# A change to a kernel

A Trainium2 kernel in Tile for eight cores. Each change is traced through the code before it is run; then its result is given, and at the end why.

## The inputs

From the reference program:

~~~python
D_MODEL = 2048
BATCH = 1
SEQ = 512
DEPTH = 1
GRID_W = 64
HEAD_DIM = 128
MIX_WIDTH = D_MODEL
NA_WIDTH = MIX_WIDTH // 2
DA_WIDTH = MIX_WIDTH - NA_WIDTH
NA_HEADS = NA_WIDTH // HEAD_DIM
DA_HEADS = DA_WIDTH // HEAD_DIM
DA_QK_DIM = HEAD_DIM // 2
NA_WIN_ROWS_MAX = 8
NA_WIN_COLS = 16
T5_BUCKETS = 32
T5_MAX_DIST = 128
D_FF = -(-8 * D_MODEL // (3 * 256)) * 256
Q_BLOCK = 128
EPS = 1e-6
PROJ_WIDTH = 3 * NA_WIDTH + 2 * DA_HEADS * 2 * DA_QK_DIM + DA_WIDTH
kernel_name = "hybrid_na_diffattn_adaln_block"
_drawn_inputs = setup_float32
def setup_float32(seed: int = 0) -> dict:
    key = jax.random.key(0)
    ks = jax.random.split(key, 20)
    f32 = jnp.float32
    D = D_MODEL
    nrm = lambda k, shape, s: jax.random.normal(k, shape, f32) * s
    return {
        "x": nrm(ks[0], (BATCH, SEQ, D), 1.0),
        "c": nrm(ks[1], (BATCH, D), 1.0),
        "w_ada": nrm(ks[2], (DEPTH, D, 6 * D), 0.5 * D ** -0.5),
        "b_ada": nrm(ks[3], (DEPTH, 6 * D), 0.01),
        "norm1_g": 1.0 + nrm(ks[4], (DEPTH, D), 0.02),
        "w_in": nrm(ks[5], (DEPTH, D, PROJ_WIDTH), D ** -0.5),
        "na_rpb": nrm(ks[6], (DEPTH, NA_HEADS, 2 * NA_WIN_ROWS_MAX - 1, 2 * NA_WIN_COLS - 1), 0.5),
        "na_out_g": 1.0 + nrm(ks[7], (DEPTH, NA_WIDTH), 0.02),
        "da_lambda": nrm(ks[8], (DEPTH, 4, DA_QK_DIM), 0.1),
        "da_subln_g": 1.0 + nrm(ks[9], (DEPTH, HEAD_DIM), 0.02),
        "t5_table": nrm(ks[10], (T5_BUCKETS, DA_HEADS), 0.5),
        "w_out": nrm(ks[11], (DEPTH, MIX_WIDTH, D), MIX_WIDTH ** -0.5),
        "norm2_g": 1.0 + nrm(ks[12], (DEPTH, D), 0.02),
        "w_gate": nrm(ks[13], (DEPTH, D, D_FF), D ** -0.5),
        "w_up": nrm(ks[14], (DEPTH, D, D_FF), D ** -0.5),
        "w_down": nrm(ks[15], (DEPTH, D_FF, D), D_FF ** -0.5),
        "final_g": 1.0 + nrm(ks[16], (D,), 0.02),
    }
def setup_float32(seed=0):
    import zlib
    import numpy as np
    out = dict(_drawn_inputs(seed))
    spreads = {}
    factors = {'b_ada': 3.978,
     'norm1_g': 8.0,
     'na_out_g': 8.0,
     'da_lambda': 5.745,
     'da_subln_g': 8.0,
     't5_table': 2.825,
     'norm2_g': 8.0,
     'final_g': 2.906}
    for name, (base, spread) in spreads.items():
        noise = np.random.default_rng([zlib.crc32(name.encode()), seed]).standard_normal(out[name].shape)
        drawn = base * np.exp(spread * noise) if base else spread * noise
        out[name] = __import__('jax').numpy.asarray(drawn.astype(out[name].dtype))
    for name, factor in factors.items():
        out[name] = (out[name] * factor).astype(out[name].dtype)
    return out
def setup_inputs():
    return {k: jnp.asarray(v).astype(jnp.bfloat16) for k, v in setup_float32(0).items()}
~~~

## The kernel

This version passes the check below. Parts that the changes do not touch are left out, as marked.

~~~python
import concourse.bass as bass
from concourse import mybir
BF = mybir.dt.bfloat16
HF = mybir.dt.float16
F32 = mybir.dt.float32
AF = mybir.ActivationFunctionType
OP = mybir.AluOpType
AX = mybir.AxisListType
EPS = 1e-6
NEG = -1.0e30
ALL = ("core_a", "core_b", "hbm")
T5_STARTS = [(-511, 15), (-90, 14), (-63, 13), (-45, 12), (-31, 11), (-22, 10), (-15, 9), (-11, 8),
             (-7, 7), (-6, 6), (-5, 5), (-4, 4), (-3, 3), (-2, 2), (-1, 1), (0, 0), (1, 17), (2, 18),
             (3, 19), (4, 20), (5, 21), (6, 22), (7, 23), (8, 24), (12, 25), (16, 26), (23, 27),
             (32, 28), (46, 29), (64, 30), (91, 31), (512, -1)]
def input_shard_spec():
    return {
        "na_rpb": (None, ALL, None, None),
        "na_out_g": (None, ALL),
        "t5_table": (None, ALL),
        "w_out": (None, None, ALL),
        "norm2_g": (None, ALL),
        "w_gate": (None, None, ALL),
        "w_up": (None, None, ALL),
        "w_down": (None, None, ALL),
        "final_g": (ALL,),
    }
def kernel(tc, ins, outs):
    nc = tc.nc
    V, S, G, T, Y = nc.vector, nc.scalar, nc.gpsimd, nc.tensor, nc.sync
# ... lines 31 to 33 left out
    def dep(a, b, sync=True):
        if not sync:
            return
        tc.add_manual_dep(a.ins, b.ins.name, mybir.DependencyInfo(
            mybir.DependencyClass.Sync if sync else mybir.DependencyClass.NoSync,
            mybir.DependencyReason.DATA), reason="order")
    queue = []
    def load(dst, src, depth=4, after=None):
        i = Y.dma_start(out=dst, in_=src)
        if len(queue) >= depth:
            dep(i, queue[-depth])
        if after is not None:
            dep(i, after)
        queue.append(i)
        return i
    PEo = tc.manual_schedule()
    with (tc.sbuf_pool(name="sb", bufs=1) as sb,
          tc.psum_pool(name="ps", bufs=1) as ps,
          tc.tile_pool(name="dr", bufs=1, space=bass.MemoryType.DRAM) as dr,
          PEo):
        NB = {"pj": 3, "sc": 2, "tr": 2, "mi": 1}
        def bank(shape, dt, name, tag="mi"):
            return ps.tile(shape, dt, name=name, tag=tag, bufs=NB[tag])
        MA = sb.tile([128, 8, 2], F32, name="MA")
        MB = sb.tile([128, 8, 2], F32, name="MB")
        M2 = sb.tile([128, 8, 4], F32, name="M2")
        ODA = sb.tile([128, 8, 512], BF, name="ODA", tag="r6", bufs=2)
        ONA = sb.tile([128, 8, 512], BF, name="ONA", tag="r6", bufs=2)
        SNA = sb.tile([128, 8, 4], F32, name="SNA")
        X2R = sb.tile([128, 2, 8, 2, 256], BF, name="X2R", tag="r7", bufs=1)
        S2R = sb.tile([128, 2, 8, 2], F32, name="S2R")
        arena = sb.tile([128, 12736], BF, name="arena", tag="r5", bufs=1)
        apos = [0]
        def at(n, dt=HF):
            o = apos[0]
            apos[0] += n
            assert apos[0] <= 12736
            return arena[:, o:o + n].bitcast(dt)
        with tc.collective(replica_groups=cores, sems=14, stream="one",
                           shared_outs=[MA[:], MB[:], M2[:], ODA[:], ONA[:], SNA[:], X2R[:], S2R[:]]) as c1:
            nhalf = sb.tile([128, 1], F32, name="nhalf")
            V.memset(nhalf[:], -0.5)
            def pw(dst, src):
                n = dst.shape[1]
                e = nhalf[:] if n == 1 else nhalf[:].to_broadcast([128, n])
                G.tensor_tensor(out=dst, in0=src, in1=e, op=OP.pow)
            def rsqrt_eps(dst, src, scale=1.0):
                V.tensor_scalar(out=dst, in0=src, scalar1=scale, scalar2=EPS, op0=OP.mult, op1=OP.add)
                pw(dst, dst)
            def gather(cc, k, dst, src, pat="R p f -> S p R f"):
                inc = cc.remote_dma_broadcast_einops(dst, src, remote_sem=cc.sems[k], repeat=pat)
                cc.wait_inc(cc.sems[k], inc, acquire=[dst])
            cg = sb.tile([32, 128], BF, name="cg")
            S.dma_start(out=cg[0:16, :], in_=ins["c"][0].rearrange("(k p) -> k p", p=128))
            S.dma_start(out=cg[16:32, :], in_=ins["norm1_g"][0].rearrange("(k p) -> k p", p=128))
            trow = sb.tile([1, 32], BF, name="trow")
            S.dma_start(out=trow[:], in_=ins["t5_table"][:, :].rearrange("a b -> b a"))
            rp = sb.tile([15, 31], BF, name="rp")
# ... lines 92 to 94 left out
            brow = sb.tile([2, 256], BF, name="brow")
            brow2 = sb.tile([4, 256], BF, name="brow2")
            ad1 = [sb.tile([128, 16, 256], BF, name=f"ad1{s}", tag="r4", bufs=2) for s in range(2)]
            winv = ins["w_in"][0].rearrange("(k p) f -> p k f", p=128)
            SEG = [3072, 4096, 5120, 0, 1024, 2048]
            wi = sb.tile([128, 16, 6, 128], BF, name="wi", tag="r1", bufs=1)
            def load_wi(k0, k1, segs):
                for s in segs:
                    load(wi[:, k0:k1, s, :], winv[:, k0:k1, bass.ds(pid * 128 + SEG[s], 128)])
            def load_ad1(s):
                for h in range(2):
                    load(ad1[s][:, 8 * h:8 * h + 8], wav[:, 8 * h:8 * h + 8, bass.ds(poff + 1024 * s, 256)])
            xa = sb.tile([128, 4, 2048], BF, name="xa", tag="r2", bufs=2)
            xn = sb.tile([128, 4, 2048], HF, name="xn", tag="r2", bufs=2)
# ... lines 109 to 119 left out
            lamt = sb.tile([128, 4, 64], BF, name="lamt")
            Y.dma_start(out=lamt[:].rearrange("p a b -> p (a b)"),
                        in_=ins["da_lambda"][:, :, :].rearrange("o a b -> o (a b)").to_broadcast([128, 256]))
            grow = sb.tile([4, 128], BF, name="grow")
# ... lines 124 to 131 left out
            xo = sb.tile([128, 4, 256], BF, name="xo", tag="xo")
            load(xo[:], xv[:, :, bass.ds(pid * 256, 256)])
            ad2 = [sb.tile([128, 16, 512], BF, name="ad2a", tag="ffa"), sb.tile([128, 16, 256], BF, name="ad2b", tag="ffb")]
            def load_ad2(t, j, s):
                for h in range(2):
                    load(t[:, 8 * h:8 * h + 8, 256 * j:256 * j + 256], wav[:, 8 * h:8 * h + 8, bass.ds(pid * 256 + 2048 * s, 256)])
# ... lines 138 to 140 left out
            onesb = sb.tile([128, 128], BF, name="onesb")
            V.memset(onesb[:], 1.0)
            ident = sb.tile([128, 128], BF, name="ident")
            G.affine_select(out=ident[:], in_=onesb[:], pattern=[[-1, 128]], compare_op=OP.is_equal, fill=0.0,
                            base=0, channel_multiplier=1)
            id16 = sb.tile([128, 128], HF, name="id16")
            V.tensor_copy(out=id16[:], in_=ident[:])
            flip = sb.tile([128, 128], BF, name="flip")
            G.affine_select(out=flip[:], in_=onesb[:], pattern=[[1, 128]], compare_op=OP.is_equal, fill=0.0,
                            base=-127, channel_multiplier=1)
            onef = sb.tile([128, 1], F32, name="onef")
            V.memset(onef[:], 1.0)
            dias = {}
            def spread_a(nm, parts, scale, n):
                sums = sb.tile([128, n], F32, name="su" + nm)
                V.tensor_reduce(out=sums[:], in_=parts, axis=AX.X, op=OP.add)
                rsqrt_eps(sums[:], sums[:], scale=scale)
                dia = sb.tile([128, n, 128], F32, name="di" + nm, tag="dia", bufs=1)
                for i in range(n):
                    V.tensor_scalar(out=dia[:, i], in0=ident[:], scalar1=sums[:, i:i + 1], scalar2=None, op0=OP.mult)
                dias[nm] = dia
            def spread_b(nm, n):
                pb_ = bank([128, n, 128], F32, "pb" + nm, "tr")
                for i in range(n):
                    T.matmul(pb_[:, i], lhsT=onef[:].to_broadcast([128, 128]), rhs=dias[nm][:, i], start=True, stop=True)
                return pb_[:].rearrange("p a b -> p (a b)")
            def colsum(dst, sq_, n):
                for i in range(n):
                    for j in range(len(sq_)):
                        T.matmul(dst[:, i:i + 1], lhsT=sq_[j][:, 128 * i:128 * i + 128], rhs=onesb[:, 0:1],
                                 start=(j == 0), stop=(j == len(sq_) - 1))
            pc = bank([128, 32], BF, "pc")
            T.transpose(pc[:], cg[:], ident[0:32, 0:32])
            ec = sb.tile([128, 16], F32, name="ec")
# ... lines 175 to 177 left out
            cs = sb.tile([128, 16], HF, name="cs")
            V.tensor_tensor(out=cs[:], in0=pc[:, 0:16], in1=ec[:], op=OP.mult)
            gn1 = sb.tile([128, 16], F32, name="gn1")
            V.tensor_copy(out=gn1[:], in_=pc[:, 16:32])
            def gemv(dst, w, c0, br, bs, bh):
                for k in range(16):
                    T.matmul(dst, lhsT=w[:, k, c0:c0 + 128], rhs=cs[:, k:k + 1], start=(k == 0), stop=False)
                T.matmul(dst, lhsT=br[:, 128 * bh:128 * bh + 128], rhs=ident[0:br.shape[0], bs:bs + 1], start=False, stop=True)
            Fr = sb.tile([1, 1024], BF, name="Fr", tag="row", bufs=1)
# ... lines 187 to 189 left out
            PB = sb.tile([15, 48], BF, name="PB")
            V.memset(PB[:], NEG)
            V.tensor_copy(out=PB[:, 15:31], in_=rp[:, 7:23])
            Fd = dr.tile([1, 1024], BF, name="Fd")
            Pd = dr.tile([15, 48], BF, name="Pd")
            EB = dr.tile([16, 15, 32], BF, name="EB")
            EA = dr.tile([2, 8, 15, 16], BF, name="EA")
# ... lines 197 to 199 left out
            BB = at(256, BF)
            BA = at(128, BF)
            pda, rda, eb, ea, fda = Pd[:], ins["na_rpb"][0, 0], EB[:], EA[:], Fd[:]
            def tables(n):
                if n == 0:
                    G.dma_start(out=Fd[:], in_=Fr[:])
                    G.dma_start(out=Pd[:], in_=PB[:])
                    for h in range(2):
                        G.dma_start(out=EA[h], in_=bass.AP(rda.tensor, rda.offset + 8 - 8 * h, [[1, 8], [31, 15], [1, 16]]))
                elif n == 1:
                    G.dma_start(out=W5, in_=bass.AP(fda.tensor, fda.offset, [[1, 128], [1, 896]]))
                    G.dma_start(out=EB[:], in_=bass.AP(pda.tensor, pda.offset, [[1, 16], [48, 15], [1, 32]]))
                    for h in range(2):
                        G.dma_start(out=tA[64 * h:64 * h + 64].rearrange("p a b -> p (a b)"),
                                    in_=bass.AP(ea.tensor, ea.offset + (1 - h) * 8 * 240, [[16, 8], [240, 8], [1, 128]]))
                else:
                    for h in range(2):
                        G.dma_start(out=tB[64 * h:64 * h + 64].rearrange("p a b -> p (a b)"),
                                    in_=bass.AP(eb.tensor, eb.offset + h * 8 * 480, [[32, 8], [480, 8], [1, 256]]))
            a1 = sb.tile([128, 16], F32, name="a1")
            def mod1(s):
                M = (MA, MB)[s]
                pm = bank([128, 2], F32, f"pm{s}")
                for h in range(2):
                    gemv(pm[:, h:h + 1], ad1[s], 128 * h, brow, s, h)
                mp = sb.tile([128, 2], F32, name=f"mp{s}")
                V.tensor_copy(out=mp[:], in_=pm[:])
                gather(c1, s, M[:], mp[:])
            def modulate(s):
                M = (MA, MB)[s]
                V.scalar_tensor_tensor(out=a1[:, 8 * s:8 * s + 8], in0=M[:, 4:8, :].rearrange("p a b -> p (a b)"), scalar=1.0,
                                       in1=gn1[:, 8 * s:8 * s + 8], op0=OP.add, op1=OP.mult)
                for k in range(8):
                    kt = 8 * s + k
                    sh = M[:, k // 2, (k % 2):(k % 2) + 1]
                    if k % 4 == 3:
                        S.activation(xT[:, kt], xT[:, kt], AF.Identity, scale=a1[:, kt:kt + 1], bias=sh)
                    else:
                        V.tensor_scalar(out=xT[:, kt], in0=xT[:, kt], scalar1=a1[:, kt:kt + 1], scalar2=sh,
                                        op0=OP.mult, op1=OP.add)
            mod1(0)
            xT = sb.tile([128, 16, 512], HF, name="xT", tag="r3", bufs=1)
            ms = sb.tile([128, 4, 2], F32, name="ms")
            rx = sb.tile([128, 4], F32, name="rx")
            CA = 1280
            def x_stat(t):
                S.activation(xn[:, t, 0:CA], xa[:, t, 0:CA], AF.Square, scale=2048.0 ** -0.5, accum_out=ms[:, t, 0:1])
                V.tensor_tensor_reduce(out=xn[:, t, CA:2048], in0=xa[:, t, CA:2048], in1=xa[:, t, CA:2048],
                                       scale=1.0 / 2048, scalar=0.0, op0=OP.mult, op1=OP.add, accum_out=ms[:, t, 1:2])
            def x_rs(t):
                V.tensor_scalar(out=rx[:, t:t + 1], in0=ms[:, t, 0:1], scalar1=ms[:, t, 1:2], scalar2=EPS, op0=OP.add, op1=OP.add)
                pw(rx[:, t:t + 1], rx[:, t:t + 1])
            def x_tr(t):
                V.tensor_scalar(out=xn[:, t], in0=xa[:, t], scalar1=rx[:, t:t + 1], scalar2=None, op0=OP.mult)
                for h in range(2):
                    pt = bank([128, 8, 128], HF, f"pt{t}{h}", (("tr", "sc"), ("tr", "sc"), ("pj", "pj"), ("pj", "mi"))[t][h])
                    for k in range(8):
                        T.transpose(pt[:, k], xn[:, t, (8 * h + k) * 128:(8 * h + k + 1) * 128], id16[:])
                    xp.append(pt)
            def x_ev(t):
                V.tensor_copy(out=xT[:, 0:8, 128 * t:128 * t + 128], in_=xp[2 * t][:])
                S.copy(out=xT[:, 8:16, 128 * t:128 * t + 128], in_=xp[2 * t + 1][:])
            xp = []
            x_stat(0)
# ... lines 264 to 276 left out
            x_ev(2)
            tables(0)
            x_ev(3)
            modulate(0)
            mod1(1)
            modulate(1)
            tables(1)
            tables(2)
            hT = xT
            wo = sb.tile([128, 16, 256], BF, name="wo", tag="r4", bufs=2)
            wov = ins["w_out"][0].rearrange("(k p) f -> p k f", p=128)
            for h in (1, 0):
                load(wo[:, 8 * h:8 * h + 8], wov[:, 8 * h:8 * h + 8])
            gu = [sb.tile([128, 5, 1408], BF, name=f"gu{q}", tag="r2", bufs=2) for q in range(2)]
            gu.append(sb.tile([128, 6, 1408], BF, name="gu2", tag="r1", bufs=1))
            wgv = ins["w_gate"][0].rearrange("(k p) f -> p k f", p=128)
            wuv = ins["w_up"][0].rearrange("(k p) f -> p k f", p=128)
            def load_gu(q, k0, n, depth):
                k = 5 * q + k0
                load(gu[q][:, k0:k0 + n, 0:704], wgv[:, k:k + n], depth)
                load(gu[q][:, k0:k0 + n, 704:1408], wuv[:, k:k + n], depth)
            for q in range(2):
                load_gu(q, 0, 2, 4)
                load_gu(q, 2, 3, 4)
            G.tensor_copy(out=BB.rearrange("p (h r c) -> p h r c", r=8, c=8), in_=tB.rearrange("p r (h c) -> p h r c", c=8))
            G.tensor_copy(out=BA.rearrange("p (h r c) -> p h r c", r=8, c=8), in_=tA.rearrange("p r (h c) -> p h r c", c=8))
            lm = sb.tile([128, 2, 64], F32, name="lm", tag="f1", bufs=3)
            lr = sb.tile([128, 2], F32, name="lr")
            V.tensor_tensor(out=lm[:], in0=lamt[:, 0:4:2], in1=lamt[:, 1:4:2], op=OP.mult)
            V.tensor_reduce(out=lr[:], in_=lm[:], axis=AX.X, op=OP.add)
            le = sb.tile([128, 2], F32, name="le")
            S.activation(le[:], lr[:], AF.Exp)
            nlam = sb.tile([128, 1], F32, name="nlam")
            V.scalar_tensor_tensor(out=nlam[:], in0=le[:, 1:2], scalar=0.2, in1=le[:, 0:1], op0=OP.subtract, op1=OP.subtract)
            pqd, pkd = bank([128, 512], F32, "pqd", "pj"), bank([128, 512], F32, "pkd", "pj")
            pvd = bank([128, 4, 128], F32, "pvd", "pj")
            first = None
            for k in range(16):
                T.matmul(pqd[:], lhsT=wi[:, k, 0], rhs=hT[:, k], start=(k == 0), stop=(k == 15))
                T.matmul(pkd[:], lhsT=wi[:, k, 1], rhs=hT[:, k], start=(k == 0), stop=(k == 15))
                for t in range(4):
                    m = T.matmul(pvd[:, t], lhsT=hT[:, k, 128 * t:128 * t + 128], rhs=wi[:, k, 2], start=(k == 0 and t == 0),
                                 stop=(k == 15), skip_group_check=True)
                    if first is None:
                        first = m
                    elif k == 0:
                        dep(m, first, False)
            qd = at(512)
            kd = at(512)
            vd = at(512).rearrange("p (a b) -> p a b", a=4)
            S.activation(qd, pqd[:], AF.Copy, scale=0.125)
            V.tensor_copy(out=kd, in_=pkd[:])
            S.copy(out=vd, in_=pvd[:])
            pg = bank([128, 4], F32, "pg")
            T.matmul(pg[:], lhsT=grow[:], rhs=ident[0:4, 0:4], start=True, stop=True)
            gcol = sb.tile([128, 4], F32, name="gcol")
            V.tensor_copy(out=gcol[:], in_=pg[:])
            g08 = sb.tile([128, 1], F32, name="g08")
            V.tensor_scalar(out=g08[:], in0=gcol[:, 3:4], scalar1=0.8, scalar2=None, op0=OP.mult)
            aT = at(2048).rearrange("p (a b) -> p a b", a=4)
            pbuf = [[at(512) for _ in range(2)] for _ in range(2)]
            dg = [at(256).rearrange("p (a b) -> p a b", a=2) for _ in range(2)]
            od = sb.tile([128, 512], BF, name="od")
            nmx = sb.tile([128, 4, 2], F32, name="nmx")
            sm = sb.tile([128, 4, 2], F32, name="sm")
            rs = sb.tile([128, 4, 2], F32, name="rs")
            def da_scores(qt):
                for m in range(2):
                    s_ = bank([128, 512], F32, f"sd{qt}{m}", "sc")
                    T.matmul(s_[:], lhsT=qd[64 * m:64 * m + 64, 128 * qt:128 * qt + 128], rhs=kd[64 * m:64 * m + 64, :],
                             start=True, stop=False)
                    T.matmul(s_[:], lhsT=flip[:], rhs=W5[:, 384 - 128 * qt:896 - 128 * qt], start=False, stop=True)
                    V.tensor_reduce(out=nmx[:, qt, m:m + 1], in_=s_[:], axis=AX.X, op=OP.max, negate=True)
                    S.activation(pbuf[m][qt % 2], s_[:], AF.Exp, bias=nmx[:, qt, m:m + 1], accum_out=sm[:, qt, m:m + 1])
            def da_diag(qt):
                V.reciprocal(out=rs[:, qt], in_=sm[:, qt])
                V.tensor_tensor(out=rs[:, qt, 1:2], in0=rs[:, qt, 1:2], in1=nlam[:], op=OP.mult)
                d = dg[qt % 2]
                for m in range(2):
                    V.tensor_scalar(out=d[:, m], in0=id16[:], scalar1=rs[:, qt, m:m + 1], scalar2=None, op0=OP.mult)
            def da_mix(qt):
                d = dg[qt % 2]
                pt = bank([128, 4, 128], F32, f"ptd{qt}", "tr")
                first = None
                for k in range(4):
                    for m in range(2):
                        a = T.matmul(pt[:, k], lhsT=pbuf[m][qt % 2][:, 128 * k:128 * k + 128], rhs=d[:, m],
                                     start=(k == 0 and m == 0), stop=(m == 1), skip_group_check=True)
                        if first is None:
                            first = a
                        elif m == 0:
                            dep(a, first, False)
                V.tensor_copy(out=aT[:, :, 128 * qt:128 * qt + 128], in_=pt[:])
            obuf = [at(128) for _ in range(2)]
            ssd = sb.tile([128, 4], F32, name="ssd")
            obs = {}
            pos = {}
            def da_out(qt):
                po = bank([128, 128], F32, f"po{qt}", "mi")
                for k in range(4):
                    T.matmul(po[:], lhsT=aT[:, k, 128 * qt:128 * qt + 128], rhs=vd[:, k], start=(k == 0), stop=(k == 3))
                S.activation(obuf[qt % 2], po[:], AF.Square, scale=128.0 ** -0.5, accum_out=ssd[:, qt:qt + 1])
                rsqrt_eps(ssd[:, qt:qt + 1], ssd[:, qt:qt + 1])
                pos[qt] = po
            def da_fin(qt):
                ob = obuf[qt % 2]
                V.tensor_scalar(out=ob, in0=pos[qt][:], scalar1=ssd[:, qt:qt + 1], scalar2=None, op0=OP.mult)
                pt = bank([128, 128], HF, f"pto{qt}", "tr")
                T.transpose(pt[:], ob, id16[:])
                V.tensor_scalar(out=od[:, 128 * qt:128 * qt + 128], in0=pt[:], scalar1=g08[:, 0:1], scalar2=None, op0=OP.mult)
            pqn, pkn = bank([128, 512], F32, "pqn", "pj"), bank([128, 512], F32, "pkn", "pj")
            pvn = bank([128, 512], F32, "pvn", "pj")
            kn_ = [0]
            def nk(n):
                for k in range(kn_[0], kn_[0] + n):
                    for p, s in ((pqn, 3), (pkn, 4), (pvn, 5)):
                        T.matmul(p[:], lhsT=wi[:, k, s], rhs=hT[:, k], start=(k == 0), stop=(k == 15))
                kn_[0] += n
            nk(1)
            da_scores(0)
            nk(3)
            for qt in range(4):
                da_diag(qt)
                da_mix(qt)
                if qt > 0:
                    da_fin(qt - 1)
                if qt == 2:
                    gather(c1, 3, ODA[:, :, 0:256], od[:, 0:256])
                if qt < 3:
                    da_scores(qt + 1)
# ... lines 407 to 411 left out
            kn = at(512)
            vn = at(512).rearrange("p (a b) -> p a b", a=4)
            vnT = at(512)
            S.activation(qn.rearrange("p (h r c) -> p h r c", h=8, r=8), pqn[:].rearrange("p (r h c) -> p h r c", r=8, h=8),
                         AF.Copy, scale=128.0 ** -0.5)
            V.tensor_copy(out=kn.rearrange("p (h r c) -> p h r c", h=8, r=8),
                          in_=pkn[:].rearrange("p (r h c) -> p h r c", r=8, h=8))
            S.copy(out=vnT.rearrange("p (h r c) -> p h r c", h=8, r=8), in_=pvn[:].rearrange("p (r h c) -> p h r c", r=8, h=8))
            da_fin(3)
            gather(c1, 4, ODA[:, :, 256:512], od[:, 256:512])
            nmn = sb.tile([128, 4], F32, name="nmn")
            smn = sb.tile([128, 4], F32, name="smn")
            rsn = sb.tile([128, 4], F32, name="rsn")
            pon = bank([128, 512], F32, "pon", "pj")
            load_gu(2, 0, 2, 3)
            load_gu(2, 2, 2, 3)
            load_gu(2, 4, 2, 3)
            gfb = sb.tile([128, 256], BF, name="gfb")
            Y.dma_start(out=gfb[:], in_=ins["final_g"][:].rearrange("(o f) -> o f", o=1).to_broadcast([128, 256]))
            wd = [sb.tile([128, 11, 256], BF, name=f"wd{q}", tag=("r4" if q < 2 else "r6"), bufs=2) for q in range(4)]
            wdv = ins["w_down"][0]
            def load_wd(q):
                for R in (2 * q, 2 * q + 1):
                    z = R % 2
                    load(wd[q][:, 5 * z:5 * z + 5], wdv[704 * R:704 * R + 640].rearrange("(i p) f -> p i f", p=128))
                    load(wd[q][64 * z:64 * z + 64, 10], wdv[704 * R + 640:704 * R + 704])
            load_wd(0)
            pnb = [at(256) for _ in range(4)]
            pTn = [at(256).rearrange("p (a b) -> p a b", a=2) for _ in range(4)]
            dgn = [at(128) for _ in range(4)]
            def na_scores(j):
                w = 128 if j == 0 else 256
                s_ = bank([128, 256], F32, f"sn{j}", ("sc", "sc", "mi", "pj")[j])
                if j == 0:
                    T.matmul(s_[0:64, 0:128], lhsT=qn[:, 0:64], rhs=kn[:, 0:128], start=True, stop=False)
                    T.matmul(s_[64:128, 0:128], lhsT=qn[:, 448:512], rhs=kn[:, 384:512], start=True, stop=False)
                    T.matmul(s_[0:64, 0:128], lhsT=flip[:, 0:64], rhs=BA, start=False, stop=True)
                    T.matmul(s_[64:128, 0:128], lhsT=flip[:, 64:128], rhs=BA, start=False, stop=True)
                else:
                    T.matmul(s_[:], lhsT=qn[:, 128 * j - 64:128 * j + 64], rhs=kn[:, 128 * j - 128:128 * j + 128],
                             start=True, stop=False)
                    T.matmul(s_[:], lhsT=flip[:], rhs=BB, start=False, stop=True)
                V.tensor_reduce(out=nmn[:, j:j + 1], in_=s_[:, 0:w], axis=AX.X, op=OP.max, negate=True)
                S.activation(pnb[j][:, 0:w], s_[:, 0:w], AF.Exp, bias=nmn[:, j:j + 1], accum_out=smn[:, j:j + 1])
            def na_diag(j):
                V.reciprocal(out=rsn[:, j:j + 1], in_=smn[:, j:j + 1])
                V.tensor_scalar(out=dgn[j], in0=id16[:], scalar1=rsn[:, j:j + 1], scalar2=None, op0=OP.mult)
            def na_mix(j):
                w = 128 if j == 0 else 256
                pt = bank([128, 2, 128], F32, f"ptn{j}", "tr")
                for b in range(w // 128):
                    T.matmul(pt[:, b], lhsT=pnb[j][:, 128 * b:128 * b + 128], rhs=dgn[j], start=True, stop=True)
                V.tensor_copy(out=pTn[j][:, 0:w // 128], in_=pt[:, 0:w // 128])
            sqn = sb.tile([128, 512], BF, name="sqn", tag="sq", bufs=2)
            def na_out(j):
                pT = pTn[j]
                if j == 0:
                    T.matmul(pon[:, 0:64], lhsT=vn[:, 0], rhs=pT[:, 0, 0:64], start=True, stop=True)
                    T.matmul(pon[:, 448:512], lhsT=vn[:, 3], rhs=pT[:, 0, 64:128], start=True, stop=True)
                    sl = [slice(0, 64), slice(448, 512)]
                else:
                    for b in range(2):
                        T.matmul(pon[:, 128 * j - 64:128 * j + 64], lhsT=vn[:, j - 1 + b], rhs=pT[:, b],
                                 start=(b == 0), stop=(b == 1))
                    sl = [slice(128 * j - 64, 128 * j + 64)]
                for z in sl:
                    S.activation(sqn[:, z], pon[:, z], AF.Square)
            pm2 = bank([128, 6], F32, "pm2", "pj")
            g1c = sb.tile([128, 2], F32, name="g1c")
            m2p = sb.tile([128, 4], F32, name="m2p")
            xTo = sb.tile([128, 2, 512], BF, name="xTo")
            def mod2(i):
                a, j, bs = ((0, 0, 2), (0, 1, 4), (1, 0, 3))[i]
                for h in range(2):
                    gemv(pm2[:, 2 * i + h:2 * i + h + 1], ad2[a], 256 * j + 128 * h, brow2, bs - 2, h)
            def mod2_done():
                V.tensor_copy(out=g1c[:], in_=pm2[:, 0:2])
                V.scalar_tensor_tensor(out=m2p[:, 0:2], in0=pm2[:, 2:4], scalar=1.0, in1=gcol[:, 0:2], op0=OP.add, op1=OP.mult)
                V.tensor_copy(out=m2p[:, 2:4], in_=pm2[:, 4:6])
            xos = {}
            def xown_pe(j):
                pt = bank([128, 4, 128], BF, f"pxo{j}", "sc")
                for t in range(4):
                    T.transpose(pt[:, t], xo[:, t, 128 * j:128 * j + 128], ident[:])
                xos[j] = pt
            def xown_ev(j):
                pt = xos[j]
                V.tensor_copy(out=xTo[:, j], in_=pt[:].rearrange("p a b -> p (a b)"))
            base = sb.tile([128, 2, 512], F32, name="base", tag="k4")
            def da_base(th, j):
                pd = bank([128, 256], F32, f"pmd{th}{j}", "pj")
                for R in range(8):
                    T.matmul(pd[:], lhsT=wo[:, 8 + R, 128 * j:128 * j + 128], rhs=ODA[:, R, 256 * th:256 * th + 256],
                             start=(R == 0), stop=(R == 7))
                V.scalar_tensor_tensor(out=base[:, j, 256 * th:256 * th + 256], in0=pd[:], scalar=g1c[:, j:j + 1],
                                       in1=xTo[:, j, 256 * th:256 * th + 256], op0=OP.mult, op1=OP.add)
            mod2(0)
            na_scores(0)
            na_scores(1)
            na_diag(0)
            na_scores(2)
            na_diag(1)
            na_scores(3)
            pvt = bank([128, 4, 128], HF, "pvt", "tr")
            for b in range(4):
                T.transpose(pvt[:, b], vnT[:, 128 * b:128 * b + 128], id16[:])
            na_mix(0)
            na_diag(2)
            S.copy(out=vn, in_=pvt[:])
            na_mix(1)
            na_diag(3)
            na_mix(2)
            na_out(0)
            na_out(1)
            na_mix(3)
            na_out(2)
            na_out(3)
            onp = sb.tile([128, 512], BF, name="onp")
            pn_nat = pon[:].rearrange("p (h r c) -> p r h c", h=8, r=8)
            on_nat = onp[:].rearrange("p (r h c) -> p r h c", r=8, h=8)
            V.tensor_scalar(out=on_nat[:, 0:4], in0=pn_nat[:, 0:4], scalar1=gcol[:, 2:3], scalar2=None, op0=OP.mult)
            S.activation(on_nat[:, 4:8], pn_nat[:, 4:8], AF.Copy, scale=gcol[:, 2:3])
            gather(c1, 5, ONA[:, :, 0:256], onp[:, 0:256])
            xown_pe(0)
            psn = bank([128, 4], F32, "psn", "tr")
            colsum(psn, [sqn[:]], 4)
            snc = sb.tile([128, 4], F32, name="snc")
            V.tensor_copy(out=snc[:], in_=psn[:])
            gather(c1, 7, SNA[:], snc[:])
            gather(c1, 6, ONA[:, :, 256:512], onp[:, 256:512])
            xown_ev(0)
            mod2(1)
            mod2(2)
            xown_pe(1)
            mod2_done()
            gather(c1, 2, M2[:], m2p[:])
            xown_ev(1)
            da_base(0, 0)
            da_base(0, 1)
            ad2c = sb.tile([128, 16, 256], BF, name="ad2c", tag="ffb")
            load_ad2(ad2c, 0, 5)
            spread_a("n", SNA[:].rearrange("p r t -> p t r"), 1.0 / 1024, 4)
            da_base(1, 0)
            da_base(1, 1)
            x2p = sb.tile([128, 2, 2, 256], BF, name="x2p")
            sqx = [sb.tile([128, 2, 256], BF, name=f"sqx{th}", tag="sq", bufs=2) for th in range(2)]
            x2ps = {}
            def na_proj(th, j):
                pd = bank([128, 256], F32, f"pmn{th}{j}", "pj")
                for R in range(8):
                    T.matmul(pd[:], lhsT=wo[:, R, 128 * j:128 * j + 128], rhs=ONA[:, R, 256 * th:256 * th + 256],
                             start=(R == 0), stop=(R == 7))
                x2ps[th, j] = pd
            def x2_make(th, j):
                t_ = sb.tile([128, 256], F32, name=f"tm{th}{j}", tag="f1", bufs=3)
                V.scalar_tensor_tensor(out=t_[:], in0=x2ps[th, j][:], scalar=g1c[:, j:j + 1],
                                       in1=rn[:, 256 * th:256 * th + 256], op0=OP.mult, op1=OP.mult)
                V.tensor_tensor(out=x2p[:, th, j], in0=t_[:], in1=base[:, j, 256 * th:256 * th + 256], op=OP.add)
                gather(c1, 8 + 2 * th + j, X2R[:, th, :, j], x2p[:, th, j])
                S.activation(sqx[th][:, j], x2p[:, th, j], AF.Square)
            def x2_sums(th):
                psx = bank([128, 2], F32, f"psx{th}", "tr")
                colsum(psx, [sqx[th][:, 0], sqx[th][:, 1]], 2)
                sxc = sb.tile([128, 2], F32, name=f"sxc{th}")
                V.tensor_copy(out=sxc[:], in_=psx[:])
                gather(c1, 12 + th, S2R[:, th], sxc[:])
            na_proj(0, 0)
            na_proj(0, 1)
            pbn = spread_b("n", 4).rearrange("p (h r c) -> p r h c", h=8, r=8)
            rn = sb.tile([128, 512], F32, name="rn")
            rn_nat = rn[:].rearrange("p (r h c) -> p r h c", r=8, h=8)
            S.copy(out=rn_nat[:, 0:4], in_=pbn[:, 0:4])
            V.tensor_copy(out=rn_nat[:, 4:8], in_=pbn[:, 4:8])
            x2_make(0, 0)
            x2_make(0, 1)
            na_proj(1, 0)
            x2_make(1, 0)
            na_proj(1, 1)
            x2_sums(0)
            x2_make(1, 1)
            pg2 = bank([128, 256], F32, "pg2")
            for k in range(8):
                T.matmul(pg2[:], lhsT=cs[:, k:k + 1].to_broadcast([128, 128]), rhs=ad2c[:, k], start=(k == 0), stop=False)
            x2_sums(1)
            for k in range(8, 16):
                T.matmul(pg2[:], lhsT=cs[:, k:k + 1].to_broadcast([128, 128]), rhs=ad2c[:, k], start=False, stop=False)
            T.matmul(pg2[:], lhsT=ident[0:4, 3:4].to_broadcast([4, 128]), rhs=brow2[:], start=False, stop=True)
            g2b = sb.tile([128, 256], F32, name="g2b")
            V.tensor_copy(out=g2b[:], in_=pg2[:])
            for q in range(1, 4):
                load_wd(q)
            sdum = sb.tile([128, 1], F32, name="sdum")
            S.activation(sdum[:], onef[:], AF.Silu)
            spread_a("x0", S2R[:, 0].rearrange("p r t -> p t r"), 1.0 / 2048, 2)
            pbx0 = spread_b("x0", 2)
            r2s = [sb.tile([128, 256], HF, name=f"r2b{th}") for th in range(2)]
            V.tensor_copy(out=r2s[0][:], in_=pbx0)
            x2t = sb.tile([128, 4, 256], BF, name="x2t", tag="xo")
            def x2_tok(t):
                pt = bank([128, 2, 128], BF, f"px{t}", "tr")
                for j in range(2):
                    T.transpose(pt[:, j], x2p[:, t // 2, j, 128 * (t % 2):128 * (t % 2) + 128], ident[:])
                V.tensor_copy(out=x2t[:, t], in_=pt[:].rearrange("p a b -> p (a b)"))
        FFa = [sb.tile([128, 4, 8, 256], BF, name="FFa0", tag="ffa")]
        FFb = [sb.tile([128, 17, 256], BF, name="FFb0", tag="ffb")]
        FF1 = sb.tile([128, 49, 256], BF, name="FF1", tag="r5", bufs=1)
        FFa.append(FF1[:, 0:32].rearrange("p (i r) f -> p i r f", i=4))
        FFb.append(FF1[:, 32:49])
        with tc.collective(replica_groups=cores, sems=12, stream="one", shared_outs=[FFa[0][:], FFb[0][:], FF1[:]]) as c2:
            h2 = sb.tile([128, 16, 512], BF, name="h2", tag="r3", bufs=1)
            KO = list(range(0, 16, 2)) + list(range(1, 16, 2))
            def make_h2(th):
                r2 = r2s[th]
                for k in KO:
                    t_ = sb.tile([128, 256], BF, name=f"ht{th}{k}", tag="ht", bufs=3)
                    V.tensor_tensor(out=t_[:], in0=X2R[:, th, k // 2, k % 2], in1=r2[:], op=OP.mult)
                    if (k // 2) % 2 == 0:
                        S.activation(h2[:, k, 256 * th:256 * th + 256], t_[:], AF.Identity,
                                     scale=M2[:, k // 2, k % 2:k % 2 + 1], bias=M2[:, k // 2, 2 + k % 2:3 + k % 2])
                    else:
                        V.tensor_scalar(out=h2[:, k, 256 * th:256 * th + 256], in0=t_[:],
                                        scalar1=M2[:, k // 2, k % 2:k % 2 + 1], scalar2=M2[:, k // 2, 2 + k % 2:3 + k % 2],
                                        op0=OP.mult, op1=OP.add)
            def mm(pt, th, i, k):
                w = gu[min(k // 5, 2)][:, k - 5 * min(k // 5, 2)]
                r = h2[:, k, 256 * th:256 * th + 256]
                if i < 5:
                    a = T.matmul(pt[:, 0], lhsT=w[:, 128 * i:128 * i + 128], rhs=r, start=(k == KO[0]), stop=(k == KO[-1]))
                    b = T.matmul(pt[:, 1], lhsT=w[:, 704 + 128 * i:832 + 128 * i], rhs=r, start=False, stop=(k == KO[-1]),
                                 skip_group_check=True)
                    if k == KO[0]:
                        dep(b, a, False)
                else:
                    T.matmul(pt[:, 0], lhsT=gu5[:, k], rhs=r,
                             start=(k == KO[0]), stop=(k == KO[-1]))
            def finish_ff(cc, k, pt, th, i):
                n = 128 if i < 5 else 64
                s_ = sb.tile([128, 256], BF, name=f"sl{th}{i}", tag="sl", bufs=2)
                S.activation(s_[0:n], pt[0:n, 0], AF.Silu)
                f_ = sb.tile([128, 256], BF, name=f"fp{th}{i}", tag="fp", bufs=2)
# ... lines 652 to 654 left out
                else:
                    u_ = sb.tile([64, 256], F32, name=f"u{th}", tag="f1", bufs=3)
# ... lines 657 to 663 left out
            gu5 = sb.tile([128, 16, 128], BF, name="gu5", tag="k4")
# ... lines 665 to 679 left out
            def rest(th, i):
                pt = bank([128, 2, 256], F32, f"gu{th}{i}", "sc" if i % 2 == 0 else "pj")
                for k in KO:
                    mm(pt, th, i, k)
                finish_ff(c2, 6 * th + i, pt, th, i)
# ... lines 685 to 690 left out
        FIN = sb.tile([128, 4, 8, 129], F32, name="FIN", tag="r7", bufs=1)
        ot = sb.tile([128, 4, 2048], BF, name="ot", tag="r3", bufs=1)
        with tc.collective(replica_groups=cores, sems=4, stream="one", shared_outs=[FIN[:]]) as c3:
            for t in range(4):
# ... lines 695 to 704 left out
                t_ = sb.tile([128, 256], F32, name=f"t1{t}", tag="f1", bufs=3)
                V.tensor_tensor(out=t_[:], in0=pd[:], in1=g2b[:], op=OP.mult)
                x3 = sb.tile([128, 256], F32, name=f"x3{t}", tag="f1", bufs=3)
                V.tensor_tensor(out=x3[:], in0=t_[:], in1=x2t[:, t], op=OP.add)
                fp = sb.tile([128, 129], F32, name=f"fin{t}", tag="fin", bufs=2)
# ... lines 710 to 712 left out
                ss = sb.tile([128, 1], F32, name=f"ss{t}")
                V.tensor_reduce(out=ss[:], in_=FIN[:, t, :, 128:129], axis=AX.XY, op=OP.add)
                rf = sb.tile([128, 1], F32, name=f"rf{t}")
# ... lines 716 to 720 left out
~~~

## The check

Each version is built for the chip and then run in the instruction-level simulator with its race detector on. The run must end, and the outputs must be finite and agree with the reference within bounds. A version can fail by a data race, a semaphore race, a deadlock, NaN or inf, wrong values, a read of memory that it has not written, or a refusal by the build. The simulator fills memory that was never written with NaN and refuses most reads of bytes that still belong to an earlier tile. Tile gives a tile its slot at its first write; tiles of one tag take their slots in the order in which the code first writes them, while other ready work may be reordered; a deadlock over slots is found when the kernel is built. The race detector takes semaphore waits and drains, with what follows from them, as order. Queue order serves between TensorE's matmuls and transposes, except in the row-tile case below; on another engine it does not order a compute instruction's write after an earlier compute instruction's read, whatever the distance. It also counts as data races, when nothing orders them, two engines on one PSUM bank and 32-partition quadrant, reads included; two matmuls from different row tiles of one tiling mode into one bank and quadrant; and two Pool instructions in which different Q7 cores both read or both write the same 16 partitions, the cores being counted from each operand's start partition. A wait on an engine's compute instruction covers its earlier compute instructions. Most reads of SBUF or PSUM bytes last written under another tensor's name are refused, padding included.

## Change 1, to the kernel above

~~~diff
--- before.py
+++ after.py
@@ -252,7 +252,7 @@
             def x_tr(t):
                 V.tensor_scalar(out=xn[:, t], in0=xa[:, t], scalar1=rx[:, t:t + 1], scalar2=None, op0=OP.mult)
                 for h in range(2):
-                    pt = bank([128, 8, 128], HF, f"pt{t}{h}", (("tr", "sc"), ("tr", "sc"), ("pj", "pj"), ("pj", "mi"))[t][h])
+                    pt = bank([128, 8, 128], HF, f"pt{t}{h}", (("tr", "sc"), ("tr", "sc"), ("pj", "pj"), ("pj", "sc"))[t][h])
                     for k in range(8):
                         T.transpose(pt[:, k], xn[:, t, (8 * h + k) * 128:(8 * h + k + 1) * 128], id16[:])
                     xp.append(pt)
@@ -277,12 +277,23 @@
             x_ev(2)
             tables(0)
             x_ev(3)
+            hT = xT
+            pqd, pkd = bank([128, 512], F32, "pqd", "pj"), bank([128, 512], F32, "pkd", "pj")
+            pvd = bank([128, 4, 128], F32, "pvd", "pj")
+            def dk(k0, k1):
+                for k in range(k0, k1):
+                    T.matmul(pqd[:], lhsT=wi[:, k, 0], rhs=hT[:, k], start=(k == 0), stop=(k == 15))
+                    T.matmul(pkd[:], lhsT=wi[:, k, 1], rhs=hT[:, k], start=(k == 0), stop=(k == 15))
+                    for t in range(4):
+                        T.matmul(pvd[:, t], lhsT=hT[:, k, 128 * t:128 * t + 128], rhs=wi[:, k, 2], start=(k == 0 and t == 0),
+                                 stop=(k == 15), skip_group_check=True)
             modulate(0)
+            dk(0, 2)
             mod1(1)
+            dk(2, 8)
             modulate(1)
             tables(1)
             tables(2)
-            hT = xT
             wo = sb.tile([128, 16, 256], BF, name="wo", tag="r4", bufs=2)
             wov = ins["w_out"][0].rearrange("(k p) f -> p k f", p=128)
             for h in (1, 0):
@@ -308,19 +319,7 @@
             S.activation(le[:], lr[:], AF.Exp)
             nlam = sb.tile([128, 1], F32, name="nlam")
             V.scalar_tensor_tensor(out=nlam[:], in0=le[:, 1:2], scalar=0.2, in1=le[:, 0:1], op0=OP.subtract, op1=OP.subtract)
-            pqd, pkd = bank([128, 512], F32, "pqd", "pj"), bank([128, 512], F32, "pkd", "pj")
-            pvd = bank([128, 4, 128], F32, "pvd", "pj")
-            first = None
-            for k in range(16):
-                T.matmul(pqd[:], lhsT=wi[:, k, 0], rhs=hT[:, k], start=(k == 0), stop=(k == 15))
-                T.matmul(pkd[:], lhsT=wi[:, k, 1], rhs=hT[:, k], start=(k == 0), stop=(k == 15))
-                for t in range(4):
-                    m = T.matmul(pvd[:, t], lhsT=hT[:, k, 128 * t:128 * t + 128], rhs=wi[:, k, 2], start=(k == 0 and t == 0),
-                                 stop=(k == 15), skip_group_check=True)
-                    if first is None:
-                        first = m
-                    elif k == 0:
-                        dep(m, first, False)
+            dk(8, 16)
             qd = at(512)
             kd = at(512)
             vd = at(512).rearrange("p (a b) -> p a b", a=4)
@@ -339,7 +338,6 @@
             od = sb.tile([128, 512], BF, name="od")
             nmx = sb.tile([128, 4, 2], F32, name="nmx")
             sm = sb.tile([128, 4, 2], F32, name="sm")
-            rs = sb.tile([128, 4, 2], F32, name="rs")
             def da_scores(qt):
                 for m in range(2):
                     s_ = bank([128, 512], F32, f"sd{qt}{m}", "sc")
@@ -349,11 +347,10 @@
                     V.tensor_reduce(out=nmx[:, qt, m:m + 1], in_=s_[:], axis=AX.X, op=OP.max, negate=True)
                     S.activation(pbuf[m][qt % 2], s_[:], AF.Exp, bias=nmx[:, qt, m:m + 1], accum_out=sm[:, qt, m:m + 1])
             def da_diag(qt):
-                V.reciprocal(out=rs[:, qt], in_=sm[:, qt])
-                V.tensor_tensor(out=rs[:, qt, 1:2], in0=rs[:, qt, 1:2], in1=nlam[:], op=OP.mult)
                 d = dg[qt % 2]
-                for m in range(2):
-                    V.tensor_scalar(out=d[:, m], in0=id16[:], scalar1=rs[:, qt, m:m + 1], scalar2=None, op0=OP.mult)
+                V.reciprocal(out=sm[:, qt], in_=sm[:, qt])
+                V.tensor_scalar(out=d[:, 0], in0=id16[:], scalar1=sm[:, qt, 0:1], scalar2=None, op0=OP.mult)
+                V.tensor_scalar(out=d[:, 1], in0=id16[:], scalar1=nlam[:], scalar2=sm[:, qt, 1:2], op0=OP.mult, op1=OP.mult)
             def da_mix(qt):
                 d = dg[qt % 2]
                 pt = bank([128, 4, 128], F32, f"ptd{qt}", "tr")
@@ -381,6 +378,8 @@
             def da_fin(qt):
                 ob = obuf[qt % 2]
                 V.tensor_scalar(out=ob, in0=pos[qt][:], scalar1=ssd[:, qt:qt + 1], scalar2=None, op0=OP.mult)
+            def da_tr(qt):
+                ob = obuf[qt % 2]
                 pt = bank([128, 128], HF, f"pto{qt}", "tr")
                 T.transpose(pt[:], ob, id16[:])
                 V.tensor_scalar(out=od[:, 128 * qt:128 * qt + 128], in0=pt[:], scalar1=g08[:, 0:1], scalar2=None, op0=OP.mult)
@@ -396,10 +395,12 @@
             da_scores(0)
             nk(3)
             for qt in range(4):
+                if qt > 0:
+                    da_fin(qt - 1)
                 da_diag(qt)
                 da_mix(qt)
                 if qt > 0:
-                    da_fin(qt - 1)
+                    da_tr(qt - 1)
                 if qt == 2:
                     gather(c1, 3, ODA[:, :, 0:256], od[:, 0:256])
                 if qt < 3:
@@ -417,17 +418,11 @@
             V.tensor_copy(out=kn.rearrange("p (h r c) -> p h r c", h=8, r=8),
                           in_=pkn[:].rearrange("p (r h c) -> p h r c", r=8, h=8))
             S.copy(out=vnT.rearrange("p (h r c) -> p h r c", h=8, r=8), in_=pvn[:].rearrange("p (r h c) -> p h r c", r=8, h=8))
-            da_fin(3)
-            gather(c1, 4, ODA[:, :, 256:512], od[:, 256:512])
             nmn = sb.tile([128, 4], F32, name="nmn")
             smn = sb.tile([128, 4], F32, name="smn")
-            rsn = sb.tile([128, 4], F32, name="rsn")
             pon = bank([128, 512], F32, "pon", "pj")
             load_gu(2, 0, 2, 3)
             load_gu(2, 2, 2, 3)
-            load_gu(2, 4, 2, 3)
-            gfb = sb.tile([128, 256], BF, name="gfb")
-            Y.dma_start(out=gfb[:], in_=ins["final_g"][:].rearrange("(o f) -> o f", o=1).to_broadcast([128, 256]))
             wd = [sb.tile([128, 11, 256], BF, name=f"wd{q}", tag=("r4" if q < 2 else "r6"), bufs=2) for q in range(4)]
             wdv = ins["w_down"][0]
             def load_wd(q):
@@ -435,7 +430,6 @@
                     z = R % 2
                     load(wd[q][:, 5 * z:5 * z + 5], wdv[704 * R:704 * R + 640].rearrange("(i p) f -> p i f", p=128))
                     load(wd[q][64 * z:64 * z + 64, 10], wdv[704 * R + 640:704 * R + 704])
-            load_wd(0)
             pnb = [at(256) for _ in range(4)]
             pTn = [at(256).rearrange("p (a b) -> p a b", a=2) for _ in range(4)]
             dgn = [at(128) for _ in range(4)]
@@ -454,8 +448,8 @@
                 V.tensor_reduce(out=nmn[:, j:j + 1], in_=s_[:, 0:w], axis=AX.X, op=OP.max, negate=True)
                 S.activation(pnb[j][:, 0:w], s_[:, 0:w], AF.Exp, bias=nmn[:, j:j + 1], accum_out=smn[:, j:j + 1])
             def na_diag(j):
-                V.reciprocal(out=rsn[:, j:j + 1], in_=smn[:, j:j + 1])
-                V.tensor_scalar(out=dgn[j], in0=id16[:], scalar1=rsn[:, j:j + 1], scalar2=None, op0=OP.mult)
+                V.reciprocal(out=smn[:, j:j + 1], in_=smn[:, j:j + 1])
+                V.tensor_scalar(out=dgn[j], in0=id16[:], scalar1=smn[:, j:j + 1], scalar2=None, op0=OP.mult)
             def na_mix(j):
                 w = 128 if j == 0 else 256
                 pt = bank([128, 2, 128], F32, f"ptn{j}", "tr")
@@ -485,7 +479,6 @@
                 for h in range(2):
                     gemv(pm2[:, 2 * i + h:2 * i + h + 1], ad2[a], 256 * j + 128 * h, brow2, bs - 2, h)
             def mod2_done():
-                V.tensor_copy(out=g1c[:], in_=pm2[:, 0:2])
                 V.scalar_tensor_tensor(out=m2p[:, 0:2], in0=pm2[:, 2:4], scalar=1.0, in1=gcol[:, 0:2], op0=OP.add, op1=OP.mult)
                 V.tensor_copy(out=m2p[:, 2:4], in_=pm2[:, 4:6])
             xos = {}
@@ -505,9 +498,9 @@
                              start=(R == 0), stop=(R == 7))
                 V.scalar_tensor_tensor(out=base[:, j, 256 * th:256 * th + 256], in0=pd[:], scalar=g1c[:, j:j + 1],
                                        in1=xTo[:, j, 256 * th:256 * th + 256], op0=OP.mult, op1=OP.add)
-            mod2(0)
             na_scores(0)
             na_scores(1)
+            da_fin(3)
             na_diag(0)
             na_scores(2)
             na_diag(1)
@@ -515,15 +508,19 @@
             pvt = bank([128, 4, 128], HF, "pvt", "tr")
             for b in range(4):
                 T.transpose(pvt[:, b], vnT[:, 128 * b:128 * b + 128], id16[:])
+            S.copy(out=vn, in_=pvt[:])
             na_mix(0)
             na_diag(2)
-            S.copy(out=vn, in_=pvt[:])
+            da_tr(3)
+            gather(c1, 4, ODA[:, :, 256:512], od[:, 256:512])
             na_mix(1)
             na_diag(3)
+            xown_pe(0)
             na_mix(2)
             na_out(0)
             na_out(1)
             na_mix(3)
+            xown_pe(1)
             na_out(2)
             na_out(3)
             onp = sb.tile([128, 512], BF, name="onp")
@@ -532,27 +529,29 @@
             V.tensor_scalar(out=on_nat[:, 0:4], in0=pn_nat[:, 0:4], scalar1=gcol[:, 2:3], scalar2=None, op0=OP.mult)
             S.activation(on_nat[:, 4:8], pn_nat[:, 4:8], AF.Copy, scale=gcol[:, 2:3])
             gather(c1, 5, ONA[:, :, 0:256], onp[:, 0:256])
-            xown_pe(0)
+            mod2(0)
             psn = bank([128, 4], F32, "psn", "tr")
             colsum(psn, [sqn[:]], 4)
             snc = sb.tile([128, 4], F32, name="snc")
             V.tensor_copy(out=snc[:], in_=psn[:])
             gather(c1, 7, SNA[:], snc[:])
             gather(c1, 6, ONA[:, :, 256:512], onp[:, 256:512])
+            V.tensor_copy(out=g1c[:], in_=pm2[:, 0:2])
             xown_ev(0)
-            mod2(1)
-            mod2(2)
-            xown_pe(1)
-            mod2_done()
-            gather(c1, 2, M2[:], m2p[:])
             xown_ev(1)
             da_base(0, 0)
             da_base(0, 1)
+            mod2(1)
+            mod2(2)
+            mod2_done()
+            gather(c1, 2, M2[:], m2p[:])
             ad2c = sb.tile([128, 16, 256], BF, name="ad2c", tag="ffb")
             load_ad2(ad2c, 0, 5)
+            load_gu(2, 4, 2, 3)
+            gfb = sb.tile([128, 256], BF, name="gfb")
+            Y.dma_start(out=gfb[:], in_=ins["final_g"][:].rearrange("(o f) -> o f", o=1).to_broadcast([128, 256]))
+            load_wd(0)
             spread_a("n", SNA[:].rearrange("p r t -> p t r"), 1.0 / 1024, 4)
-            da_base(1, 0)
-            da_base(1, 1)
             x2p = sb.tile([128, 2, 2, 256], BF, name="x2p")
             sqx = [sb.tile([128, 2, 256], BF, name=f"sqx{th}", tag="sq", bufs=2) for th in range(2)]
             x2ps = {}
@@ -577,6 +576,7 @@
                 gather(c1, 12 + th, S2R[:, th], sxc[:])
             na_proj(0, 0)
             na_proj(0, 1)
+            da_base(1, 0)
             pbn = spread_b("n", 4).rearrange("p (h r c) -> p r h c", h=8, r=8)
             rn = sb.tile([128, 512], F32, name="rn")
             rn_nat = rn[:].rearrange("p (r h c) -> p r h c", r=8, h=8)
@@ -584,10 +584,11 @@
             V.tensor_copy(out=rn_nat[:, 4:8], in_=pbn[:, 4:8])
             x2_make(0, 0)
             x2_make(0, 1)
+            da_base(1, 1)
             na_proj(1, 0)
+            x2_sums(0)
             x2_make(1, 0)
             na_proj(1, 1)
-            x2_sums(0)
             x2_make(1, 1)
             pg2 = bank([128, 256], F32, "pg2")
             for k in range(8):
~~~

### Trace

1. The hunks in the diff's order.
 - `x_tr`: pt31 moves from PSUM tag mi to sc.
 - The projection `pqd/pkd/pvd` becomes `dk`, called as dk(0,2), dk(2,8) and dk(8,16) around mod1(1) and modulate(1); `hT` is bound earlier and the no-op `dep(..., False)` goes.
 - `rs` goes; `da_diag` inverts `sm` in place and uses two scalars for d[:,1].
 - `da_fin` splits off `da_tr` (transpose, `od`); da_fin now precedes da_diag.
 - da_fin(3), da_tr(3) and gather 4 move into the NA section; `rsn` goes; load_gu(2,4), gfb and load_wd(0) move down.
 - mod2(0), the g1c copy, xown_pe, mod2(1), mod2(2), gather 2, da_base(1,*) and x2_sums(0) move; the `vn` copy moves up.

2. pt31 in sc (2 slots). The sc order is pt01, pt11, pt31, then sd00. pt31 needs the slot of pt01, released by `S.copy(... in_=xp[1])` of x_ev(0). The calls of x_ev(0), x_ev(1) and x_tr(3) are in left-out lines, so their relative order is not guessed at. The printed lines show only x_ev(2) and x_ev(3) at the end, both after the left-out block. Size: 8*128*2 = 2048 bytes, one bank. sd00 takes pt11's slot, and sd01 takes pt31's after x_ev(3).

3. Are dk's inputs ready? dk(0,2) reads hT[:,0..1] and dk(2,8) reads hT[:,2..7]. modulate(0) writes kt = 0..7 and stands before both calls. dk(8,16) reads kt = 8..15, written by modulate(1), which precedes it. All wi loads were coded earlier, since no `load_wi` call is printed after x_ev(2). The in-place writes of modulate(1) touch kt 8..15 only, so they cannot meet dk's earlier reads.

4. Does pvd's accumulation survive the split? At k=0, t=0 has start; t=1..3 at k=0 find clear bits and overwrite, per the Trainium skill's PSUM page, and k=1..15 add. pm1's `start=True` between dk(0,2) and dk(2,8) clears only its own bank (tag mi), not pvd's. The removed `dep(m, first, False)` returned at `if not sync: return`, so no edge is lost. MATMULs start and complete in program order, as the skill's TensorE page says.

5. pj slots (3) at the front: pt20, pt21, pt30, then pqd, pkd, pvd. First writes come in dk(0,2), after x_ev(2) and x_ev(3) in program order. pm1 in mi follows pm0, copied out in mod1(0). On the PE, mod1(1) now waits behind modulate(0), hence behind gather 0; gather 0 needs only mod1(0) of every core. No cycle there.

6. da_diag. `V.reciprocal(out=sm[:, qt], in_=sm[:, qt])` covers both columns after both Exp accumulations of that qt. d[:,1] = id16 * nlam * (1/sm1), the same product as before. nlam and sm are both F32, which the shared-dtype rule for two pointer scalars asks for. da_scores(qt+1) writes other columns of sm. nlam was written earlier. smn is inverted the same way, and its column j is accumulated once.

7. da_fin/da_tr, by trips. qt=0: neither runs. qt=1: da_fin(0) scales po0 into obuf[0], then mix(1), then da_tr(0) writes od[0:128]. qt=2: da_fin(1), da_tr(1) writes od[128:256], and then gather 3 sends 0:256, complete. qt=3: da_fin(2), da_tr(2). The da_out calls are in left-out lines; `pos[qt]` must be set before the next trip, as it also had to be for the old da_fin. po1 in mi (1 slot) needs po0 read by da_fin(0), which now comes earlier, so the wait only shortens.

8. Tail of DA: could sn2 in mi block on po3? The order is na_scores(0), na_scores(1), da_fin(3), ..., na_scores(2). da_fin(3) reads po3 before sn2's first write, and sn0 and sn1 are in sc. da_tr(3) reads obuf[1] afterwards, writes od[384:512], and gather 4 follows it with od[256:384] already written at qt=3.

9. tr slots (2): pvt, ptn0, pto3, ptn1, ptn2, ptn3, psn. pto3 needs pvt or ptn0 released: `S.copy(out=vn, in_=pvt[:])` now stands right after the transposes, and ptn0 is copied at once by V. `vn` is ready before na_out(0). sc: pxo0 and pxo1 follow sn0 and sn1, whose Exp reads precede; no further sc tile is written until the gate/up stage, after xown_ev(1).

10. pj slots again, by first write: sn3, pon (na_out(0)), pm2 (mod2(0)), pmd00, pmd01, pmn00, pmn01, pmd10, pmd11, pmn10, pmn11. pqn, pkn and pvn have been evacuated before sn3, pon and pm2. pmd00 takes sn3's slot, and pmd01 that or pon's, whose readers (onp, sqn) come earlier. pm2 lives until mod2_done, before pmn00. Then pmn00, pmn01 and pmd10 fill three; V drains pmd10 at once. pmd11 follows x2_make(0,0) and x2_make(0,1). pmn10 and pmn11 find slots. Nothing waits on a later release.

11. pm2 is now read in the middle: g1c copies columns 0:2, later mod2(1) writes columns 2:4 in the same bank. A bank conflict? Tile serializes same-bank accesses of two engines within a tensor, so the matmul waits for the copy. mod2(1)'s start clears bits, not data, and columns 0:2 are already copied out. g1c is written before its first reader, da_base(0,0).

12. `base`: da_base(0,*) precedes x2_make(0,*), da_base(1,0) precedes x2_make(1,0), and da_base(1,1) precedes x2_make(1,1). xTo[:,0] and xTo[:,1] are both evacuated before da_base(0,0). The ODA halves come from gathers 3 and 4, both earlier.

13. Loads. ad2c (ffb) reuses ad2b, last read by mod2(2), which stays ahead of the load. On the sync queue load_gu(2,4), gfb and wd0 then sit behind it; nothing that mod2(2) needs sits behind ad2c. wd0's r4 slot was ad1[1]'s, free since mod1(1); wd1 still comes after all of wo's reads. The `queue[-depth]` edges all point to earlier loads.

14. Gathers: each k keeps its own semaphore, used once; the order is the same on every core. x2_sums(0) reads both halves of sqx[0] after x2_make(0,0) and (0,1); its psx0 takes a tr slot after psn. finish_ff, partly left out, is not changed.

15. Weighing: no race, unread write or slot cycle is found in the printed lines. The riskiest new access is the mid-life read of pm2, closed by `V.tensor_copy(out=g1c[:], in_=pm2[:, 0:2])` standing between mod2(0) and mod2(1) under Tile's bank tracking. The remaining doubt is pt31's slot, since x_ev(0) stands in unseen lines. The forecast is that the version passes, with a slot deadlock as the next possibility.

Verdict before the run: it passes the check (chance of passing: 82 in 100).

### Result

The version passed the check.

## Why change 1 passed

A near version deadlocked:

~~~text
concourse.bass_interp.DeadlockException: Deadlock detected!
Tile sn2_812 (needed by I-813, InstMatmult from kernel.py::444) is waiting for a slot of tag 'mi' of pool 'ps' (bufs=1); all of that tag's slots are held by po3_765.
Tile ad2c_1020 (needed by I-1021, InstDMACopy from kernel.py::42) is waiting for a slot of tag 'ffb' of pool 'sb' (bufs=1); all of that tag's slots are held by ad2b_181.
If the tiles on a line above must be live at the same time, raise bufs= for their tag or give some of them another tag.
Core 0, ins I-814, InstMatmult from kernel.py::446 deadlocked waiting for instruction I-813, InstMatmult from kernel.py::444 to start in instruction I-814
[cut]
~~~

From that version to this one:

~~~diff
--- before.py
+++ after.py
@@ -349,6 +349,7 @@
             def da_diag(qt):
                 d = dg[qt % 2]
-                V.tensor_scalar(out=d[:, 0], in0=id16[:], scalar1=sm[:, qt, 0:1], scalar2=None, op0=OP.divide)
-                V.tensor_scalar(out=d[:, 1], in0=id16[:], scalar1=nlam[:], scalar2=sm[:, qt, 1:2], op0=OP.mult, op1=OP.divide)
+                V.reciprocal(out=sm[:, qt], in_=sm[:, qt])
+                V.tensor_scalar(out=d[:, 0], in0=id16[:], scalar1=sm[:, qt, 0:1], scalar2=None, op0=OP.mult)
+                V.tensor_scalar(out=d[:, 1], in0=id16[:], scalar1=nlam[:], scalar2=sm[:, qt, 1:2], op0=OP.mult, op1=OP.mult)
             def da_mix(qt):
                 d = dg[qt % 2]
@@ -448,5 +449,6 @@
                 S.activation(pnb[j][:, 0:w], s_[:, 0:w], AF.Exp, bias=nmn[:, j:j + 1], accum_out=smn[:, j:j + 1])
             def na_diag(j):
-                V.tensor_scalar(out=dgn[j], in0=id16[:], scalar1=smn[:, j:j + 1], scalar2=None, op0=OP.divide)
+                V.reciprocal(out=smn[:, j:j + 1], in_=smn[:, j:j + 1])
+                V.tensor_scalar(out=dgn[j], in0=id16[:], scalar1=smn[:, j:j + 1], scalar2=None, op0=OP.mult)
             def na_mix(j):
                 w = 128 if j == 0 else 256
@@ -499,4 +501,5 @@
             na_scores(0)
             na_scores(1)
+            da_fin(3)
             na_diag(0)
             na_scores(2)
@@ -507,5 +510,4 @@
                 T.transpose(pvt[:, b], vnT[:, 128 * b:128 * b + 128], id16[:])
             S.copy(out=vn, in_=pvt[:])
-            da_fin(3)
             na_mix(0)
             na_diag(2)
~~~

The weak place is tag mi, which has one slot (`"mi": 1`). `da_out` puts po3 there, and `na_scores(2)` puts sn2 there through `("sc", "sc", "mi", "pj")[j]`. The last reader of po3 is the `V.tensor_scalar(out=ob, in0=pos[qt][:], ...)` of da_fin(3). This change moves that call out of its old place before the NA section, so its new place must still precede sn2's first write. It does: `da_fin(3)` stands after `na_scores(1)` and before `na_scores(2)`.

The near version called da_fin(3) after `S.copy(out=vn, in_=pvt[:])`, behind na_scores(2) and the pvt transposes. Its message says that sn2, needed by the matmul I-813, waits for the mi slot held by po3_765. The read of po3 in da_fin(3) is a VectorE instruction, and in code order the `V.tensor_reduce` of na_scores(2), which reads sn2, stands ahead of it on that engine. So po3's release waits for sn2's matmuls, and they wait for po3's slot. The ad2c line is likely a consequence: ad2b's last reader, mod2(2), stands behind the same matmul. The deciding rule, tags first written in code order with a slot freed only after its tile's last access, and each engine kept to its written order by `tc.manual_schedule()`, comes from the stated check, the message and the kernel. The divide hunks do not appear in the message.

On a chip. No chip run of this version is shown, and a pass in the simulator leaves that open.

The trace in hindsight. Step 8 decided it: it set da_fin(3)'s read of po3 ahead of sn2's write into the single mi slot, which the near version's message confirms.

Step 10 holds: before pmd00 the three pj slots hold sn3, pon and pm2, and pm2 is read until mod2_done, so pmd00 and pmd01 have only the slots of sn3 and pon, as the step says.

Step 15 ranked the pm2 read as riskiest; the near run points to po3 and sn2 instead.

Steps 2, 3 and 7 rested on left-out lines (x_ev(0), the wi loads, the da_out calls). The pass settles the doubt over pt31's slot.

To carry over. When the last read of a PSUM tile in a one-slot tag is moved later, find the next tile of that tag in code order and check that the read still comes before that tile's first write.
